# A change to a kernel

A Trainium2 kernel in raw Bass. Each change is traced through the code before it is run; then its result is given, and at the end why.

## The inputs

From the reference program:

~~~python
D_MODEL = 1024
BATCH = 1
SEQ = 1024
DEPTH = 1
DEC_BATCH = 8
DEC_SEQ = 8
PAST_LEN = 1024
PAGE_SIZE = 128
HEAD_DIM = 64
NSA_HEADS = 8
NSA_KV_HEADS = 2
NSA_GROUP = NSA_HEADS // NSA_KV_HEADS
CMP_BLOCK = 32
CMP_STRIDE = 16
CMP_HIDDEN = 2 * HEAD_DIM
SEL_BLOCK = 64
N_SELECT = 16
WINDOW = 512
FOX_HEADS = 8
N_BUCKETS = 32
MAX_DISTANCE = 128
D_FF = 2816
CONV_W = 3
PLE_DIM = 256
Q_BLOCK = 128
ALPHA = (2.0 * DEPTH) ** 0.25
BETA = (8.0 * DEPTH) ** -0.25
LN_EPS = 1e-5
NSA_Q_W = NSA_HEADS * HEAD_DIM
NSA_KV_W = NSA_KV_HEADS * HEAD_DIM
NSA_GATE_W = NSA_HEADS * 3
FOX_W = FOX_HEADS * HEAD_DIM
IN_SPLITS = (NSA_Q_W, 6 * NSA_KV_W, NSA_GATE_W, FOX_W, FOX_W, FOX_W, FOX_HEADS, D_MODEL, D_MODEL)
D_IN = sum(IN_SPLITS)
kernel_name = "hybrid_nsa_fox_decoder_step"
~~~

The reference program's inputs, by name, type and shape:

~~~text
x_prompt: float32 [1, 1024, 1024]
x_sample: float32 [8, 8, 1024]
p_prompt: float32 [1, 1, 1024, 256]
p_sample: float32 [1, 8, 8, 256]
cache_fox_kv: float32 [1, 80, 128, 2, 8, 64]
cache_fox_logf: float32 [1, 80, 128, 8]
cache_nsa_kv: float32 [1, 80, 128, 4, 2, 64]
state_nsa_win: float32 [1, 8, 512, 2, 2, 64]
state_ffn_conv: float32 [1, 8, 2, 2816]
page_table: int32 [8, 8]
w_in: float32 [1, 1024, 4896]
b_forget: float32 [1, 8]
nsa_cmp_pe: float32 [1, 2, 32, 64]
nsa_cmp_w1: float32 [1, 2, 32, 64, 128]
nsa_cmp_w2: float32 [1, 2, 128, 64]
rel_bias: float32 [32, 8]
w_branch_a: float32 [1, 512, 1024]
w_branch_b: float32 [1, 512, 1024]
w_out: float32 [1, 1024, 1024]
ln1_g: float32 [1, 1024]
ln1_b: float32 [1, 1024]
ln2_g: float32 [1, 1024]
ln2_b: float32 [1, 1024]
w_ffn_up: float32 [1, 1024, 2816]
w_ffn_gate: float32 [1, 1024, 2816]
ffn_conv_w: float32 [1, 3, 2816]
ffn_conv_b: float32 [1, 2816]
w_ffn_down: float32 [1, 2816, 1024]
w_ple: float32 [1, 256, 1024]
w_ple_gate: float32 [1, 1024, 1024]
~~~

## The kernel

This version passes the check below. Parts that the changes do not touch are left out, as marked.

~~~python
from contextlib import ExitStack
import concourse.bass as bass
from concourse import mybir
F32 = mybir.dt.float32
I32 = mybir.dt.int32
ALU = mybir.AluOpType
ACT = mybir.ActivationFunctionType
P = 128
D = 1024
KD = D // P
T = 1024
NREQ, TQ = 8, 8
PAST = 1024
PAGE = 128
NPAGE = PAST // PAGE
R = T + NREQ * TQ
NT = (R + P - 1) // P
RP = NT * P
NTP = T // P
HD = 64
NG, NKVH = 4, 2
FW = 512
CMP_N = (T - 32) // 16 + 1
# ... lines 24 to 30 left out
SCALE = HD ** -0.5
# ... lines 32 to 40 left out
BLOCKS = ((0, 512), (512, 512), (1024, R - T))
CMP, SLC, WIN, FOX = 0, 1, 2, 3
def split(w, n=512):
    return [(s, min(n, w - s)) for s in range(0, w, n)]
class Core:
    def __init__(self, nc, dram, ctx):
        self.nc, self.dram, self.ctx, self.live = nc, dram, ctx, []
        self.ps = ctx.enter_context(nc.psum_tensor("ps", [P, 8, 512], F32))
        self.bank = self.ps[:].rearrange("p b n -> p (b n)")
    def sems(self, *names):
        new = [self.nc.alloc_semaphore(name=n) for n in names]
        self.live += new
        return new
# ... lines 54 to 59 left out
def project_rows(k, keep, io):
    nc, ps, bank = k.nc, k.ps, k.bank
    with ExitStack() as local:
        def sb(name, shape):
            return local.enter_context(nc.sbuf_tensor(name, shape, F32))
# ... lines 65 to 70 left out
        weights_in = k.sems("w_kv4_in", "w_win_in", "w_fk_in", "w_fv_in")
        (const_in, x_in, x_free, x_turned, turned_a, turned_b, xT_stored, kv4_ready, win_ready,
         fk_ready, fv_ready, ff_ready, kv4_staged, win_staged, fk_staged, fv_staged, ff_staged, pool_copied,
         rows_stored, stage_free, fk_turned, fk_saved, keys_turned, keys_saved) = k.sems(
# ... lines 75 to 81 left out
        def _(sp):
# ... lines 83 to 87 left out
            with sp.Fori(0, NT) as i:
                sp.wait_ge(x_turned, 2 * i + 2)
                sp.dma_start(x_rows[:], io["x_all"][bass.ds((i + 1) * P, P), :]).then_inc(x_in, 16)
                rows = bass.ds(i * P, P)
                sp.wait_ge(kv4_staged, i + 1)
                sp.dma_start(io["o_nsa_kv"][rows, :], kv4[:]).then_inc(rows_stored, 16)
                sp.wait_ge(win_staged, i + 1)
                sp.dma_start(io["o_win_rows"][rows, :], win_gate[:, 0:256]).then_inc(rows_stored, 16)
                sp.wait_ge(fk_staged, i + 1)
                sp.dma_start(io["o_fox_kv"][rows, 0:FW], fk[:]).then_inc(rows_stored, 16)
                sp.wait_ge(fv_staged, i + 1)
                sp.dma_start(io["o_fox_kv"][rows, FW:2 * FW],
# ... lines 100 to 148 left out
        def _(dve):
            with dve.Fori(0, NT) as i:
# ... lines 151 to 164 left out
                nc.vector.tensor_copy(keep.keyT[:, :, bass.ds(i * P, P)],
                                      ps[:, 0, 0:2 * P].rearrange("p (c n) -> p c n", c=2)).then_inc(keys_saved, 1)
        @block.gpsimd
        def _(pool):
            pool.sem_inc(xT_stored, 1)
            pool.sem_inc(stage_free, 1)
            with pool.Fori(0, NT) as i:
# ... lines 172 to 175 left out
                nc.gpsimd.tensor_copy(keep.v_slc[:, bass.ds(i, 1), :],
                                      kv4[:, 384:512].rearrange("p (o n) -> p o n", o=1)).then_inc(pool_copied, 1)
                pool.wait_ge(win_staged, i + 1)
                nc.gpsimd.tensor_copy(keep.v_win[:, bass.ds(i, 1), :],
# ... lines 180 to 184 left out
                pool.sem_inc(stage_free, 1)
def bias_tile(io, h, masked, first, rows, width):
    row = io["bias_rows"][h if isinstance(h, int) else bass.ds(h, 1)]
    return bass.AP(row.tensor, row.offset + (NDIST if masked else 0) + DIST0 + first, [[2 * NDIST - 1, rows], [1, width]])
def forget_and_bias(k, keep, io):
    nc, ps, bank = k.nc, k.ps, k.bank
    with ExitStack() as local:
        def sb(name, shape):
            return local.enter_context(nc.sbuf_tensor(name, shape, F32))
        bf = sb("bf", [P, 8])
        z, neg_abs, e, ln, w, logf = (sb(n, [P, NT, 8]) for n in ("z", "neg_abs", "e_abs", "ln_w", "w1p", "logf_rows"))
        ones = sb("ones_scan", [8, T])
        neg_logf = sb("neg_logf", [8, T])
        neg_c = sb("neg_c", [8, T])
# ... lines 199 to 201 left out
        (bias_in, z_done, act_done, dve_step, logf_done, logf_stored, logf_turned, logfT_done, neg_done, table_set,
         table_ready, rev_done, rev_stored, toeplitz_done, sums_done, sums_stored) = k.sems(
# ... lines 204 to 253 left out
        def _(dve):
# ... lines 255 to 276 left out
            step(nc.vector.tensor_scalar(neg_logf[:], keep.logfT[:, 0:T], -1.0, None, ALU.mult))
            nc.vector.tensor_tensor_scan(neg_c[:], ones[:], neg_logf[:], 0.0, ALU.mult, ALU.add).then_inc(sums_done, 1)
def project_queries(k, keep, io):
    nc, ps, bank = k.nc, k.ps, k.bank
    with ExitStack() as local:
        w_nsa = local.enter_context(nc.sbuf_tensor("w_nsa", [P, KD, P], F32))
        w_fox = local.enter_context(nc.sbuf_tensor("w_fox", [P, KD, P], F32))
        wn_in, wf_in, nsa_ready, fox_ready, nsa_saved, fox_saved = k.sems(
# ... lines 285 to 288 left out
        def _(sp):
            with sp.Fori(0, NG) as g:
                sp.wait_ge(nsa_saved, g + 1)
                for kvh in range(NKVH):
                    sp.dma_start(w_nsa[:, :, kvh * HD:(kvh + 1) * HD],
                                 w_in[:, :, bass.ds(C_NQ + kvh * NG * HD + g * HD, HD)]).then_inc(wn_in, 16)
# ... lines 295 to 309 left out
        def _(act):
            act.sem_inc(nsa_saved, 1)
            with act.Fori(0, NG) as g:
                act.wait_ge(nsa_ready, g + 1)
                nc.scalar.activation(keep.qT[:, bass.ds(g, 1), :].rearrange("p o n -> p (o n)"), bank[:, 0:R],
                                     ACT.Copy, scale=SCALE).then_inc(nsa_saved, 1)
        @block.vector
        def _(dve):
            dve.sem_inc(fox_saved, 1)
            with dve.Fori(0, NG) as g:
                dve.wait_ge(fox_ready, g + 1)
                nc.vector.tensor_scalar(keep.qfT[:, bass.ds(g, 1), :].rearrange("p o n -> p (o n)"),
# ... lines 322 to 328 left out
class Compressor:
    def __init__(self, sb, tag):
        self.w1 = sb("cmp_w1" + tag, [P, 2, 16, P])
        self.w2 = sb("cmp_w2" + tag, [P, 2, HD])
# ... lines 333 to 348 left out
def compressed_kv(pe, cw, out):
    for h in range(2):
        pe.matmul(out[h * HD:(h + 1) * HD, 0:CMP_N], cw.w2[:, 0, :], cw.hid[:, 0, h, :], start=True, stop=True)
    for h in range(2):
        mm = pe.matmul(out[0:CMP_N, HD + h * HD:HD + (h + 1) * HD], cw.hid[:, 1, h, :], cw.w2[:, 1, :], start=True, stop=True)
    return mm
def compress_prompt(k, keep, io):
    nc, ps, bank = k.nc, k.ps, k.bank
    with ExitStack() as local:
        def sb(name, shape):
            return local.enter_context(nc.sbuf_tensor(name, shape, F32))
        cw = Compressor(sb, "_p")
        raw = sb("cmp_raw_p", [P, 4, 4, 2, HD])
        (cw_in, raw_in, pb_ready, pb_saved, raw_turned, rawT_a, rawT_b, hid_ready, hid_saved, kcvc_ready,
         kcvc_saved) = k.sems(
            "cw_in", "raw_in", "pb_ready", "pb_saved", "raw_turned", "rawT_a", "rawT_b", "hid_ready", "hid_saved",
            "kcvc_ready", "kcvc_saved")
        block = local.enter_context(nc.Block())
        @block.sync
        def _(sp):
            load_compressor(sp, io, cw, cw_in)
            src = io["o_nsa_kv"][0:T, 0:256].rearrange("(r q two) (c d) -> r two q c d", q=P, two=2, d=HD)
            for r in range(4):
                for par in range(2):
                    sp.dma_start(raw[:, r, :, par, :], src[r, par]).then_inc(raw_in, 16)
        @block.tensor
        def _(pe):
            pe.wait_ge(cw_in, 16 * COMPRESSOR_DMAS)
            position_bias(pe, cw, ps[:, 2, :]).then_inc(pb_ready, 1)
            pe.wait_ge(raw_in, 16 * 8)
            for c in range(4):
                if c >= 2:
                    pe.wait_ge((rawT_a, rawT_b)[c % 2], 1)
                for r in range(4):
                    mm = pe.transpose(ps[:, c % 2, r * P:(r + 1) * P], raw[:, r, c].rearrange("p t d -> p (t d)"), keep.ident[:])
                mm.then_inc(raw_turned, 1)
            pe.wait_ge(rawT_a, 2)
            pe.wait_ge(rawT_b, 2)
            hidden_layer(pe, cw, ps[:, 3, :]).then_inc(hid_ready, 1)
            pe.wait_ge(hid_saved, 2)
            compressed_kv(pe, cw, ps[:, 4, :]).then_inc(kcvc_ready, 1)
        @block.scalar
        def _(act):
            for c in (0, 2):
                act.wait_ge(raw_turned, c + 1)
                nc.scalar.copy(cw.rawT[:, c, :], ps[:, 0, :]).then_inc(rawT_a, 1)
            act.wait_ge(hid_ready, 1)
            act.wait_ge(pb_saved, 1)
            for kv in range(2):
                nc.scalar.activation(cw.hid[:, kv].rearrange("p h n -> p (h n)"),
                                     ps[:, 3, kv * 2 * CMP_N:(kv + 1) * 2 * CMP_N], ACT.Gelu_apprx_tanh,
                                     bias=cw.bias[:, kv:kv + 1]).then_inc(hid_saved, 1)
        @block.vector
        def _(dve):
            dve.wait_ge(pb_ready, 1)
            nc.vector.tensor_copy(cw.bias[:], ps[:, 2, 0:2]).then_inc(pb_saved, 1)
            for c in (1, 3):
                dve.wait_ge(raw_turned, c + 1)
                nc.vector.tensor_copy(cw.rawT[:, c, :], ps[:, 1, :]).then_inc(rawT_b, 1)
            dve.wait_ge(kcvc_ready, 1)
            nc.vector.tensor_copy(keep.kcT[:, 0:CMP_N], ps[:, 4, 0:CMP_N]).then_inc(kcvc_saved, 1)
            nc.vector.tensor_copy(keep.vc[0:CMP_N, :], ps[0:CMP_N, 4, HD:HD + P]).then_inc(kcvc_saved, 1)
class Unit:
    def __init__(self, n, i, half, branch):
        self.n, self.i, self.half, self.branch = n, i, half, branch
        self.group = 2 * i + half
        if branch == CMP:
            self.k0, self.width = 0, 8 * i + 7
        elif branch == WIN:
            t0 = max(0, i - WINDOW // P)
            self.k0, self.width = t0 * P, (i + 1 - t0) * P
        else:
            self.k0, self.width = 0, (i + 1) * P
        self.tiles = [(self.k0 // P + j, s, w) for j, (s, w) in enumerate(split(self.width, P))]
UNITS = [Unit(((i * 2 + half) * 4 + j), i, half, br)
         for i in range(NTP) for half in range(2) for j, br in enumerate((SLC, FOX, WIN, CMP))]
WIDE = [u for u in UNITS if len(u.tiles) > 4]
NU, NWIDE, NGROUP = len(UNITS), len(WIDE), 2 * NTP
def prompt_attention(k, keep, io):
    nc, ps, bank = k.nc, k.ps, k.bank
# ... lines 429 to 435 stand in the diff
        bias_win = sb("bias_win_sb", [P, 2, WINDOW + P])
        bias_fox = sb("bias_fox_sb", [P, 2, T])
        diag_fox = sb("diag_fox", [P, 2, NTP, P])
        causal = sb("causal", [P, P])
        probs = sb("probs", [P, 3, T])
        probsT = sb("probsT", [P, 8, P])
        nmax = sb("nmax", [P, 4, 2])
        sums = sb("sums", [P, 4, 4])
# ... lines 444 to 454 stand in the diff
            base = (u.n % 2) * 1024
            return bank[:, base + s:base + s + (u.width if w is None else w)]
        block = local.enter_context(nc.Block())
        @block.sync
        def _(sp):
            sp.dma_start(causal[:], io["c_causal"]).then_inc(mask_in, 16)
            sp.wait_ge(io["toeplitz_done"], 16 * 8)
            with sp.Fori(0, NG) as g:
                for half in range(2):
                    sp.dma_start(bias_slc[:, half, :], bias_tile(io, half * NG + g, False, P - T, P, T)).then_inc(bias_in, 16)
                    sp.dma_start(bias_win[:, half, :], bias_tile(io, half * NG + g, True, -WINDOW, P, WINDOW + P)).then_inc(bias_in, 16)
                    row = io["neg_sums"][bass.ds(2 * g + half, 1), :]
                    sp.dma_start(bias_fox[:, half, :], bass.AP(row.tensor, row.offset, [[0, P], [1, T]])).then_inc(bias_in, 16)
                sp.wait_ge(outT_saved, NTP * g + NTP)
                sp.sem_inc(sp_passed, 1)
# ... lines 470 to 485 stand in the diff
                                            causal[:].rearrange("p (o n) -> p o n", o=1).broadcast_to([P, NTP, P]),
                                            ALU.add).then_inc(diag_ready, 1)
                for n in range(NGROUP):
                    i, half = n // 2, n % 2
                    o = out[:, i % 2, :, half, :]
                    pool.wait_ge(scaled, NGROUP * g + n + 1)
                    nc.gpsimd.tensor_tensor(o[:, CMP], o[:, CMP], o[:, SLC], ALU.add).then_inc(comb_step, 1)
                    pool.wait_ge(comb_step, NGROUP * g + n + 2)
                    nc.gpsimd.tensor_tensor(o[:, CMP], o[:, CMP], o[:, WIN], ALU.add).then_inc(combined, 1)
                pool.wait_ge(outT_saved, NTP * g + NTP)
# ... lines 496 to 504 stand in the diff
            def out_turned(g, i):
                pe.wait_ge(combined, NGROUP * g + 2 * i + 2)
                for j, br in enumerate((CMP, FOX)):
                    mm = pe.transpose(ps[:, 5, j * P:(j + 1) * P],
# ... lines 509 to 515 stand in the diff
                    n = NU * g + u.n
                    if u.n in wide_no and u.n % 8 == 4:
                        pe.wait_ge(outT_saved, NTP * g + u.i)
                    pe.wait_ge(probs_ready, n + 1)
                    pe.sem_inc(pe_passed, 1)
                    for j, (kt, s, w) in enumerate(u.tiles):
                        mm = pe.transpose(ps[0:w, 4 + j // 4, (j % 4) * P:(j % 4 + 1) * P],
                                          probs[:, u.n % 3, s:s + w], keep.ident[:])
                        if j == min(3, len(u.tiles) - 1):
                            mm.then_inc(turned0, 1)
                        elif j == len(u.tiles) - 1:
                            mm.then_inc(turned1, 1)
                    if u.n + 2 < NU:
                        scores(UNITS[u.n + 2])
                    pe.wait_ge(probsT0, n + 1)
                    if u.n in wide_no:
# ... lines 532 to 542 stand in the diff
                        out_turned(g, u.i - 1)
                out_turned(g, NTP - 1)
                pe.wait_ge(outT_saved, NTP * g + NTP)
        @block.vector
        def _(dve):
            def logits(g, u):
                dve.wait_ge(scores_ready, NU * g + u.n + 1)
                dve.sem_inc(dve_passed, 1)
                dst = probs[:, u.n % 3, 0:u.width]
                if u.branch == FOX:
                    first = u.width - P
                    if first:
                        nc.vector.tensor_tensor_reduce(dst[:, 0:first], scores_psum(u, 0, first), bias_fox[:, u.half, 0:first],
                                                       -1.0, FLOOR, ALU.add, ALU.min, nmax[:, u.n % 4, 1:2]).then_inc(half_max, 1)
                        dve.wait_ge(half_max, (NTP - 1) * 2 * g + (u.i - 1) * 2 + u.half + 1)
                        dve.sem_inc(dve_passed, 1)
                    nc.vector.tensor_tensor_reduce(dst[:, first:], scores_psum(u, first, P), diag_fox[:, u.half, u.i, :],
                                                   -1.0, nmax[:, u.n % 4, 1:2] if first else FLOOR,
                                                   ALU.add, ALU.min, nmax[:, u.n % 4, 0:1]).then_inc(logits_ready, 1)
                    return
                if u.branch == SLC:
                    bias = bias_slc[:, u.half, T - u.width:T]
                elif u.branch == WIN:
                    bias = bias_win[:, u.half, WINDOW + P - u.width:WINDOW + P]
                else:
                    first = T - P + 31 - u.i * P
                    bias = bias_slc[:, u.half, first:first + 16 * (u.width - 1) + 1:16]
                nc.vector.tensor_tensor_reduce(dst, scores_psum(u), bias, -1.0, FLOOR, ALU.add, ALU.min,
                                               nmax[:, u.n % 4, 0:1]).then_inc(logits_ready, 1)
            def scale(g, n):
                i, half = n // 2, n % 2
                dve.wait_ge(pv_ready, NU * g + 4 * n + 4)
                base = 3 * NGROUP * g + 3 * n
                nc.vector.tensor_scalar(coef[:], sums[:, n % 4, :], TINY, None, ALU.max).then_inc(coef_step, 1)
                dve.wait_ge(coef_step, base + 1)
                nc.vector.reciprocal(coef[:], coef[:]).then_inc(coef_step, 1)
                dve.wait_ge(coef_step, base + 2)
                nc.vector.tensor_tensor(coef[:], coef[:], gate[:, i, half, :], ALU.mult).then_inc(coef_step, 1)
                dve.wait_ge(coef_step, base + 3)
# ... lines 582 to 593 stand in the diff
                for u in UNITS:
                    n = NU * g + u.n
                    dve.wait_ge(turned0, n + 1)
                    w, m = u.tiles[0][2], min(4, len(u.tiles))
                    nc.vector.tensor_copy(probsT[0:w, 0:m, :], ps[0:w, 4, 0:m * P].rearrange("p (j q) -> p j q", j=m)).then_inc(probsT0, 1)
                    if u.n + 2 < NU:
                        logits(g, UNITS[u.n + 2])
                    if u.n % 4 == 0 and u.n:
                        scale(g, u.group - 1)
                scale(g, NGROUP - 1)
        @block.scalar
        def _(act):
            def exps(g, u):
                act.wait_ge(logits_ready, NU * g + u.n + 1)
                p_ = probs[:, u.n % 3, 0:u.width]
                nc.scalar.activation(p_, p_, ACT.Exp, bias=nmax[:, u.n % 4, 0:1], scale=-1.0,
                                     accum_out=sums[:, u.group % 4, u.branch:u.branch + 1]).then_inc(probs_ready, 1)
            def save_out(g, i):
                act.wait_ge(outT_ready, NTP * g + i + 1)
                nc.scalar.copy(keep.qT[:, bass.ds(g, 1), i * P:(i + 1) * P].rearrange("p o n -> p (o n)"), ps[:, 5, 0:P])
# ... lines 614 to 620 stand in the diff
                    if u.n in wide_no:
                        act.wait_ge(turned1, NWIDE * g + wide_no[u.n] + 1)
                        m = len(u.tiles) - 4
                        nc.scalar.copy(probsT[:, 4:4 + m, :], ps[:, 5, 0:m * P].rearrange("p (j q) -> p j q", j=m)).then_inc(probsT1, 1)
                    if u.n + 2 < NU:
                        exps(g, UNITS[u.n + 2])
                    if u.n % 8 == 2 and u.i >= 1:
                        save_out(g, u.i - 1)
                save_out(g, NTP - 1)
def load_pages(sp, io, b, cache_pages, ids):
    return [sp.value_load(ids[0:1, bass.ds(b * NPAGE + p, 1)], min_val=0, max_val=cache_pages - 1) for p in range(NPAGE)]
def request_attention(k, keep, io):
    nc, ps, bank = k.nc, k.ps, k.bank
    KEYS = PAST + TQ
    with ExitStack() as local:
        def sb(name, shape, dt=F32):
            return local.enter_context(nc.sbuf_tensor(name, shape, dt))
        cw = Compressor(sb, "_r")
        ids = sb("page_ids", [1, NREQ * NPAGE], I32)
        k_fox, v_fox = sb("k_pages", [P, NPAGE, FW]), sb("v_pages", [P, NPAGE, FW])
        kv_slc = sb("slc_pages", [P, NPAGE, 2 * P])
        raw = sb("cmp_raw_r", [P, 4, 4, 2, HD])
        kv_win = sb("win_buf", [P, 4, 2 * P])
        logf_pages = sb("logf_pages", [P, NPAGE, 8])
        new_fox, new_nsa, new_win = sb("new_fox", [TQ, 2 * FW]), sb("new_nsa", [TQ, 512]), sb("new_win", [TQ, 2 * P])
        k_foxT, k_slcT, k_winT = sb("k_foxT", [P, 4, KEYS]), sb("k_slcT", [P, KEYS]), sb("k_winT", [P, WINDOW + TQ])
        q_nsa, q_fox = sb("q_nsa_r", [P, 64]), sb("q_fox_r", [P, 4 * 80])
        neg_c = sb("neg_c_r", [8, KEYS])
        one, zero = sb("one", [8, 1]), sb("zero", [64, 1])
        kcT, vc = sb("kcT_r", [P, 64]), sb("vc_r", [64, P])
        bias_slc, bias_win = sb("bias_slc_r", [64, KEYS]), sb("bias_win_r", [64, WINDOW + TQ])
        new_mask = sb("new_mask", [64, TQ])
        p_fox, p_win = sb("p_fox", [64, KEYS]), sb("p_win", [64, WINDOW + TQ])
        p_slc = p_fox
        p_cmp, p_cmp_n, p_cmp_g = sb("p_cmp", [64, 64]), sb("p_cmp_n", [64, 64]), sb("p_cmp_g", [64, 64])
        pT_fox, pT_win = sb("pT_fox", [P, 9, 64]), sb("pT_win", [P, 5, 64])
        pT_slc = pT_fox
        pT_cmp, pT_gated = sb("pT_cmp", [64, 64]), sb("pT_gated", [64, 64])
        overlap, same, spread = sb("overlap", [CMP_N, 17]), sb("same", [64, 64]), sb("spread", [8, 64])
        block_no, block_mask = sb("block_no", [64, 16]), sb("block_mask", [64, 16])
        importance, pick = sb("importance", [64, 17]), sb("pick", [64, 16])
        gates = sb("gates_r", [64, NREQ, 3])
        nmax, sums, coef = sb("nmax_r", [64, 4]), sb("sums_r", [64, 4]), sb("coef_r", [64, 4])
        (gate_rows_out, ready_in, cw_in, win_copied, early_in, late_in, queries_ready, neg_c_ready, dve_step, turned,
         act_saved, dve_saved, hid_ready, hid_saved, kcvc_ready, kcvc_saved, scores_ready, logits_ready, probs_ready,
         scaled, imp_ready, imp_saved, out_ready, out_saved, pb_ready, pb_saved, set_ready, dve_noted, pe_noted) = k.sems(
            "gate_rows_out", "ready_in", "cw_in_r", "win_copied", "early_in", "late_in", "queries_ready",
            "neg_c_ready", "dve_step_r", "turned_r", "act_saved", "dve_saved", "hid_ready_r", "hid_saved_r",
            "kcvc_ready_r", "kcvc_saved_r", "scores_ready_r", "logits_ready_r", "probs_ready_r", "scaled_r",
            "imp_ready", "imp_saved", "out_ready", "out_saved", "pb_ready_r", "pb_saved_r", "set_ready",
            "dve_noted", "pe_noted")
        TURNS = ["logf0", "logf1"] + [f"fox{p}" for p in range(8)] + [f"raw{c}" for c in range(4)] + [
            "fox_new", "slc0", "slc1", "slc_new", "win", "win_new", "p_fox", "p_fox_new", "p_cmp", "p_win",
            "p_gated", "p_win_new", "p_slc", "p_slc_new"]
        NTURN = len(TURNS)
        EARLY = TURNS.index("raw3") + 1
        F, W, C, S = 0, 1, 2, 3
        EARLY_DMAS, LATE_DMAS = 4 * NPAGE, 2 * NPAGE + 4
        row0 = T
        cache_pages = io["cache_fox_kv"].shape[1]
        block = local.enter_context(nc.Block())
        @block.sync
        def _(sp):
            sp.dma_start(ids[:], bass.AP(io["page_table"].tensor, 0, [[NREQ * NPAGE, 1], [1, NREQ * NPAGE]])).then_inc(gate_rows_out, 16)
            sp.dma_start(io["gate_rows"], keep.gates[0:64, NTP, :]).then_inc(gate_rows_out, 16)
            load_compressor(sp, io, cw, cw_in)
            sp.dma_start(io["o_win_sample"][:, 0:WINDOW - TQ, :],
                         io["state_nsa_win"][0].rearrange("b t k h d -> b t (k h d)")[:, TQ:WINDOW, :]).then_inc(win_copied, 16)
            sp.dma_start(io["o_win_sample"][:, WINDOW - TQ:WINDOW, :],
                         io["o_win_rows"][row0:R, :].rearrange("(b t) c -> b t c", t=TQ)).then_inc(win_copied, 16)
            for name, dst in (("c_newmask", new_mask), ("c_overlap", overlap), ("c_same", same), ("c_spread", spread),
                              ("c_block", block_no)):
                sp.dma_start(dst[:], io[name]).then_inc(ready_in, 16)
            for h in range(8):
                for w, dst, first, n in ((0, bias_slc, 0, KEYS), (1, bias_win, PAST - WINDOW, WINDOW + TQ)):
                    sp.dma_start(dst[h * 8:(h + 1) * 8, :], bias_tile(io, h, w, first - PAST, TQ, n)).then_inc(ready_in, 16)
            sp.wait_ge(gate_rows_out, 32)
            for h in range(8):
                sp.dma_start(gates[h * 8:(h + 1) * 8, :, :],
                             bass.AP(io["gate_rows"].tensor, h * 3, [[24, TQ], [24 * TQ, NREQ], [1, 3]])).then_inc(ready_in, 16)
            with sp.Fori(0, NREQ) as b:
                pages = load_pages(sp, io, b, cache_pages, ids)
                sp.wait_ge(turned, NTURN * b + EARLY)
                for p in range(NPAGE):
# ... lines 705 to 707 left out
                    sp.dma_start(k_fox[:, p, :], fox[:, 0, :]).then_inc(early_in, 16)
                    pairs = nsa[:, 0:256].rearrange("(q two) (c d) -> two q c d", two=2, d=HD)
# ... lines 710 to 712 left out
                rows = bass.ds(row0 + b * TQ, TQ)
                sp.dma_start(new_fox[:], io["o_fox_kv"][rows, :]).then_inc(late_in, 16)
                sp.dma_start(new_nsa[:], io["o_nsa_kv"][rows, :]).then_inc(late_in, 16)
                sp.dma_start(new_win[:], io["o_win_rows"][rows, :]).then_inc(late_in, 16)
                sp.dma_start(kv_win[:], io["state_nsa_win"][0, bass.ds(b, 1)].rearrange("o (j p) k h d -> p (o j) (k h d)", p=P)).then_inc(late_in, 16)
                for p in range(NPAGE):
# ... lines 719 to 721 left out
                    sp.dma_start(v_fox[:, p, :], fox[:, 1, :]).then_inc(late_in, 16)
            sp.wait_ge(win_copied, 32)
        @block.gpsimd
        def _(pool):
            for t in (q_nsa, q_fox):
# ... lines 727 to 730 left out
        def _(pe):
            pe.sem_inc(turned, NTURN)
            pe.sem_inc(out_ready, 2)
# ... lines 734 to 738 left out
            with pe.Fori(0, NREQ) as b:
# ... lines 740 to 742 left out
                def turn(name, items):
                    n = state["n"]
                    assert TURNS[n] == name
                    if n >= 2:
                        saved(n - 2)
                        pe.sem_inc(pe_noted, 1)
                    for rows, cols, src in items:
                        kk = src.shape[0]
                        mm = pe.transpose(ps[0:rows, n % 2, cols[0]:cols[1]], src, keep.ident[0:kk, 0:kk])
# ... lines 752 to 754 left out
                for half in range(2):
                    turn(f"logf{half}", [(8, (j * P, (j + 1) * P), logf_pages[:, 4 * half + j, :]) for j in range(4)])
                for p in range(NPAGE):
                    turn(f"fox{p}", [(P, (c * P, (c + 1) * P), k_fox[:, p, c * P:(c + 1) * P]) for c in range(4)])
# ... lines 759 to 769 left out
                for s, w in split(KEYS):
                    for c in range(4):
                        pe.matmul(ps[0:64, 2 + s // 512, 0:w], q_fox[:, c * 64:(c + 1) * 64], k_foxT[:, c, s:s + w],
# ... lines 773 to 778 left out
                for half in range(2):
                    turn(f"slc{half}", [(P, (j * P, (j + 1) * P), kv_slc[:, 4 * half + j, 0:P]) for j in range(4)])
# ... lines 781 to 786 left out
                for s, w in split(WINDOW + TQ):
                    mm = pe.matmul(ps[0:64, 5 + s // 512, 0:w], q_nsa[:], k_winT[:, s:s + w], start=True, stop=True)
                mm.then_inc(scores_ready, 1)
                pe.matmul(ps[0:64, 7, 0:CMP_N], q_nsa[:], kcT[:, 0:CMP_N], start=True, stop=True).then_inc(scores_ready, 1)
                pe.wait_ge(logits_ready, 4 * b + F + 1)
                for s, w in split(KEYS):
                    mm = pe.matmul(ps[0:64, 2 + s // 512, 0:w], q_nsa[:], k_slcT[:, s:s + w], start=True, stop=True)
# ... lines 794 to 796 left out
                pe.wait_ge(scaled, 5 * b + 1)
# ... lines 798 to 802 left out
                for c in range(4):
                    for j in range(9):
                        kk = P if j < 8 else TQ
                        v = v_fox[:, j, c * P:(c + 1) * P] if j < 8 else new_fox[:, FW + c * P:FW + (c + 1) * P]
# ... lines 807 to 809 left out
                pe.wait_ge(scaled, 5 * b + 2)
                turn("p_cmp", [(CMP_N, (0, 64), p_cmp_n[:, 0:CMP_N])])
                saved(TURNS.index("p_cmp"))
                pe.sem_inc(pe_noted, 1)
                pe.matmul(ps[0:64, 7, 64:81], pT_cmp[0:CMP_N, :], overlap[:], start=True, stop=True).then_inc(imp_ready, 1)
                pe.wait_ge(imp_saved, b + 1)
                pe.sem_inc(pe_noted, 1)
                pe.matmul(ps[0:64, 7, 96:113], same[:], importance[:], start=True, stop=True).then_inc(imp_ready, 1)
                pe.wait_ge(scaled, 5 * b + 4)
# ... lines 819 to 821 left out
                pe.wait_ge(scaled, 5 * b + 5)
# ... lines 823 to 826 left out
                parts = [(vc[0:CMP_N, :], pT_gated[0:CMP_N, :])]
# ... lines 828 to 873 left out
        def _(dve):
            dve.sem_inc(out_saved, 2)
# ... lines 876 to 878 left out
            with dve.Fori(0, NREQ) as b:
# ... lines 880 to 889 left out
                def logits(j, dst, scores, bias):
                    dve.wait_ge(scores_ready, 4 * b + j + 1)
                    dve.sem_inc(dve_noted, 1)
# ... lines 893 to 901 left out
                tok = bass.ds(T + b * TQ, TQ)
                for h in range(2):
                    rows = slice(h * HD, (h + 1) * HD)
                    nc.vector.tensor_copy(q_nsa[rows, h * 32:(h + 1) * 32].rearrange("p (g t) -> p g t", t=TQ), keep.qT[rows, :, tok])
                    nc.vector.tensor_copy(q_fox[rows, :].rearrange("p (c x) -> p c x", c=4)[:, :, h * 8:h * 8 + 8],
                                          keep.qfT[rows, :, tok]).then_inc(queries_ready, 1)
# ... lines 908 to 920 left out
                nc.vector.tensor_copy(kcT[:, 0:CMP_N], ps[:, 6, 0:CMP_N]).then_inc(kcvc_saved, 1)
                nc.vector.tensor_copy(vc[0:CMP_N, :], ps[0:CMP_N, 6, HD:HD + P]).then_inc(kcvc_saved, 1)
# ... lines 923 to 928 left out
                nc.vector.tensor_scalar(p_fox[:], p_fox[:], coef[:, F:F + 1], None, ALU.mult).then_inc(scaled, 1)
                save("p_fox_new", pT_fox[0:TQ, 8, :], ps[0:TQ, 1, 0:64])
                over_sum(C)
                nc.vector.tensor_scalar(p_cmp_n[:, 0:CMP_N], p_cmp[:, 0:CMP_N], coef[:, C:C + 1], None, ALU.mult).then_inc(scaled, 1)
                dve.wait_ge(scaled, 5 * b + 2)
                nc.vector.tensor_scalar(p_cmp_g[:, 0:CMP_N], p_cmp_n[:, 0:CMP_N],
                                        gates[:, bass.ds(b, 1), CMP:CMP + 1].rearrange("p o j -> p (o j)"), None, ALU.mult).then_inc(scaled, 1)
                over_sum(W, WIN)
                nc.vector.tensor_scalar(p_win[:], p_win[:], coef[:, W:W + 1], None, ALU.mult).then_inc(scaled, 1)
                dve.wait_ge(out_ready, 2 * b + 3)
                dve.sem_inc(dve_noted, 1)
                for h in range(2):
                    rows = slice(h * HD, (h + 1) * HD)
                    ins = nc.vector.tensor_copy(keep.qfT[rows, :, tok],
                                                ps[rows, 5, 0:64].rearrange("p (c x) -> p c x", c=4)[:, :, h * 8:h * 8 + 8])
# ... lines 944 to 960 left out
                over_sum(S, SLC)
                nc.vector.tensor_scalar(p_slc[:], p_slc[:], coef[:, S:S + 1], None, ALU.mult).then_inc(scaled, 1)
                save("p_slc_new", pT_slc[0:TQ, 8, :], ps[0:TQ, 1, 0:64])
                dve.wait_ge(out_ready, 2 * b + 4)
                dve.sem_inc(dve_noted, 1)
                for h in range(2):
                    rows = slice(h * HD, (h + 1) * HD)
                    ins = nc.vector.tensor_copy(keep.qT[rows, :, tok],
                                                ps[rows, 6, h * 32:(h + 1) * 32].rearrange("p (g t) -> p g t", t=TQ))
                ins.then_inc(out_saved, 1)
                assert state["n"] == STEPS
def merge_branches(k, keep, io):
    nc, ps, bank = k.nc, k.ps, k.bank
    with ExitStack() as local:
        def sb(name, shape):
            return local.enter_context(nc.sbuf_tensor(name, shape, F32))
# ... lines 977 to 980 left out
        w_there = k.sems("merge_w0_in", "merge_w1_in")
        products, sig_done, half_done, merged = k.sems("merge_products", "merge_sig", "merge_half", "merged_done")
        w_in = io["w_in"][0].rearrange("(k p) f -> p k f", p=P)
        w_a = io["w_branch_a"][0].rearrange("(h g d) f -> h d g f", h=NKVH, d=HD)
# ... lines 985 to 987 left out
        def _(sp):
            with sp.Fori(0, KD // 2) as c2:
                for e in range(2):
                    cols = bass.ds((2 * c2 + e) * P, P)
# ... lines 992 to 994 left out
                    for h in range(NKVH):
                        sp.dma_start(w_branch[e][h * HD:(h + 1) * HD, 0], w_a[h][:, :, cols]).then_inc(w_there[e], 16)
                    sp.dma_start(w_branch[e][:, 1], w_b[:, :, cols]).then_inc(w_there[e], 16)
        @block.tensor
        def _(pe):
            with pe.Fori(0, KD // 2) as c2:
                for e in range(2):
                    pe.wait_ge(w_there[e], 80 * c2 + 80)
                    for b, (t0, n) in enumerate(BLOCKS):
                        j = 3 * e + b
                        pe.wait_ge(merged, 6 * c2 + j + 5)
                        for side, o in ((0, keep.qT), (1, keep.qfT)):
# ... lines 1007 to 1022 left out
        def _(dve):
            dve.sem_inc(merged, 6)
# ... lines 1025 to 1035 left out
def add_product(k, io, tag, weights, kk, src, res):
    nc, ps, bank = k.nc, k.ps, k.bank
    with ExitStack() as local:
        w = [local.enter_context(nc.sbuf_tensor(f"w_{tag}{e}", [P, kk, P], F32)) for e in range(2)]
        w_there = k.sems(f"{tag}_w0_in", f"{tag}_w1_in")
        product, added = k.sems(f"{tag}_product", f"{tag}_added")
# ... lines 1042 to 1061 left out
        def _(dve):
            dve.sem_inc(added, 6)
# ... lines 1064 to 1070 left out
def normalise(k, io, tag, gain, shift, r):
    nc, ps, bank = k.nc, k.ps, k.bank
    with ExitStack() as local:
        def sb(name, shape):
            return local.enter_context(nc.sbuf_tensor(f"{tag}_{name}", shape, F32))
# ... lines 1076 to 1078 left out
        set_up, gs_in, mean_ready, centred, squared, var_ready, std_done, rstd_done, scaled, done = k.sems(*(
            f"{tag}_{x}" for x in ("set_up", "gs_in", "mean_ready", "centred", "squared", "var_ready", "std_done",
                                   "rstd_done", "scaled", "done")))
# ... lines 1082 to 1105 left out
        def _(act):
# ... lines 1107 to 1120 left out
            for b, (t0, n) in enumerate(BLOCKS):
                for c in range(KD):
                    if c % 2 == 0:
                        act.wait_ge(scaled, PARTS * b + c // 2 + 1)
# ... lines 1125 to 1127 left out
        def _(dve):
# ... lines 1129 to 1133 left out
            for b, (t0, n) in enumerate(BLOCKS):
# ... lines 1135 to 1138 left out
                for q in range(PARTS):
                    x = r[:, 2 * q:2 * q + 2, t0:t0 + n]
                    nc.vector.tensor_tensor(x, x, rstd[:, b:b + 1, 0:n].broadcast_to([P, 2, n]), ALU.mult).then_inc(scaled, 1)
def gated_ffn(k, keep, io):
    nc, ps, bank = k.nc, k.ps, k.bank
    x = keep.xT
    TAIL = 2 + 2 * NREQ
    with ExitStack() as local:
        def sb(name, shape):
            return local.enter_context(nc.sbuf_tensor(name, shape, F32))
        w_ug = [sb(f"w_ug{e}", [P, 2, KD, P]) for e in range(2)]
        up = [sb(f"up{e}", [P, 2 + T]) for e in range(2)]
# ... lines 1151 to 1158 left out
        w_there = k.sems("ug_w0_in", "ug_w1_in")
        (taps_in, prev_in, prev_turned, prevT_saved, zeroed, chunk_set, products, up_saved, conv_step, conv_ready,
         gelu_done, h_done, tail_set, tail_turned, tail_saved, tail_out,
         pool_noted) = k.sems(
# ... lines 1163 to 1169 left out
        def _(sp):
# ... lines 1171 to 1174 left out
            with sp.Fori(0, NFF // 2) as c2:
                for e in range(2):
                    cols = bass.ds((2 * c2 + e) * P, P)
                    sp.wait_ge(h_done, 6 * c2 + 3 * e + 3)
                    sp.dma_start(w_ug[e][:, 0], w_up[:, :, cols]).then_inc(w_there[e], 16)
                    sp.dma_start(w_ug[e][:, 1], w_gate[:, :, cols]).then_inc(w_there[e], 16)
# ... lines 1181 to 1185 left out
        def _(pool):
            for e in range(2):
                nc.gpsimd.memset(up[e][:, 0:2], 0.0).then_inc(zeroed, 1)
            pool.sem_inc(tail_set, 4)
            pool.wait_ge(prevT_saved, 1)
            pool.wait_ge(taps_in, 64)
            with pool.Fori(0, NFF // 2) as c2:
# ... lines 1193 to 1197 left out
                for e in range(2):
                    pool.wait_ge(up_saved, 6 * c2 + 3 * e + 3)
                    pool.wait_ge(tail_turned, 2 * c2 + e + 1)
                    pool.sem_inc(pool_noted, 1)
                    nc.gpsimd.tensor_copy(tail[e][:, 0:2], up[e][:, T:T + 2]).then_inc(tail_set, 1)
                    nc.gpsimd.tensor_copy(tail[e][:, 2:TAIL].rearrange("p (b r) -> p b r", r=2), up_r[e][:, :, TQ:TQ + 2]).then_inc(tail_set, 1)
        @block.tensor
        def _(pe):
            pe.sem_inc(tail_turned, 2)
# ... lines 1207 to 1226 left out
        def _(act):
            act.wait_ge(prev_turned, 1)
            nc.scalar.copy(prevT[:].rearrange("p c r -> p (c r)"), ps[:, 6, 0:16 * NFF]).then_inc(prevT_saved, 1)
            act.sem_inc(tail_saved, 1)
# ... lines 1231 to 1253 left out
        def _(dve):
            dve.sem_inc(h_done, 6)
            with dve.Fori(0, NFF // 2) as c2:
                for j in range(6):
# ... lines 1258 to 1261 left out
                    if j % 3 < 2:
                        rows = [up[e][:, t0 + a:t0 + a + n] for a in range(3)]
                        c = conv[:, j % 3, 0:n]
                    else:
                        rows = [up_r[e][:, :, a:a + TQ] for a in range(3)]
                        c = conv[:, 2, 0:n].rearrange("p (b t) -> p b t", t=TQ)
                    base = 12 * c2 + 2 * j
                    nc.vector.tensor_scalar(c, rows[0], cur[e][:, 0:1], cur[e][:, 3:4], ALU.mult, ALU.add).then_inc(conv_step, 1)
                    dve.wait_ge(conv_step, base + 1)
                    nc.vector.scalar_tensor_tensor(out=c, in0=rows[1], scalar=cur[e][:, 1:2], in1=c, op0=ALU.mult, op1=ALU.add).then_inc(conv_step, 1)
                    dve.wait_ge(conv_step, base + 2)
                    nc.vector.scalar_tensor_tensor(out=c, in0=rows[2], scalar=cur[e][:, 2:3], in1=c, op0=ALU.mult, op1=ALU.add).then_inc(conv_ready, 1)
# ... lines 1274 to 1276 left out
def layer_output(k, keep, io):
    nc, ps, bank = k.nc, k.ps, k.bank
    x = keep.xT
    KP = PLE // P
    with ExitStack() as local:
        def sb(name, shape):
            return local.enter_context(nc.sbuf_tensor(name, shape, F32))
# ... lines 1284 to 1289 left out
        rows = [sb(f"y_rows{e}", [P, NT, P]) for e in range(2)]
        w_there = k.sems("ple_w0_in", "ple_w1_in")
        (p_in, p_turned, p_saved, products, sig_done, half_done, y_done, y_turned, rows_saved, rows_free, stored0, stored1) = k.sems(
# ... lines 1293 to 1299 left out
        def _(sp):
            sp.dma_start(p_rows[:], io["p_all"].rearrange("(i p) f -> p i f", p=P)).then_inc(p_in, 16)
            with sp.Fori(0, KD // 2) as c2:
                for e in range(2):
                    cols = bass.ds((2 * c2 + e) * P, P)
                    sp.wait_ge(y_done, 6 * c2 + 3 * e + 3)
                    sp.dma_start(w_g[e][:], wg[:, :, cols]).then_inc(w_there[e], 16)
                    sp.dma_start(w_p[e][:], wp[:, :, cols]).then_inc(w_there[e], 16)
        @block.gpsimd
        def _(pool):
            pool.sem_inc(rows_free, 2)
            with pool.Fori(0, KD // 2) as c2:
                for e in range(2):
                    cols = bass.ds((2 * c2 + e) * P, P)
                    pool.wait_ge(rows_saved, 4 * c2 + 2 * e + 4)
                    pool.dma_start(io["o_y"][0:T, cols].rearrange("(i p) f -> p i f", p=P), rows[e][:, 0:NTP, :]).then_inc(stored[e], 16)
                    pool.dma_start(io["o_y"][T:R, cols], rows[e][0:R - T, NTP, :]).then_inc(stored[e], 16)
                for e in range(2):
                    pool.wait_ge(stored[e], 32 * c2 + 32)
                    pool.sem_inc(rows_free, 1)
        @block.tensor
        def _(pe):
            pe.sem_inc(y_turned, 2)
# ... lines 1323 to 1348 left out
        def _(act):
# ... lines 1350 to 1352 left out
            act.sem_inc(rows_saved, 2)
            with act.Fori(0, KD // 2) as c2:
                for e in range(2):
# ... lines 1356 to 1361 left out
                    nc.scalar.copy(rows[e][:, 0:NTP, :], ps[:, 4:6, :].rearrange("p b (i f) -> p (b i) f", i=4)).then_inc(rows_saved, 1)
                    nc.scalar.copy(rows[e][0:R - T, NTP, :], ps[0:R - T, 6, 0:P]).then_inc(rows_saved, 1)
        @block.vector
        def _(dve):
            dve.sem_inc(y_done, 6)
# ... lines 1367 to 1378 left out
def hybrid_nsa_fox_step(nc, io):
    with ExitStack() as ctx:
        k = Core(nc, io, ctx)
        keep = Keep()
        io["rev"] = k.scratch("rev_dram", (8, 2 * NDIST))
        io["bias_rows"] = k.scratch("bias_rows", (8, P, 2 * NDIST))
        io["neg_sums"] = k.scratch("neg_sums", (8, T))
        io["gate_rows"] = k.scratch("gate_rows", (NREQ * TQ, 24))
        def sb(stack, name, shape):
            return stack.enter_context(nc.sbuf_tensor(name, shape, F32))
        keep.ident = sb(ctx, "ident", [P, P])
        keep.logfT = sb(ctx, "logfT", [8, RP])
        keep.gates = sb(ctx, "gates", [P, NT, 24])
        keep.xT = sb(ctx, "xT", [P, KD, RP])
        mixers = ctx.enter_context(ExitStack())
        keep.qT = sb(mixers, "qT", [P, NG, R])
        keep.qfT = sb(mixers, "qfT", [P, 4, R])
        with ExitStack() as early:
            keep.fkT = sb(early, "fkT", [P, 4, RP])
            keep.keyT = sb(early, "keyT", [P, 2, RP])
            keep.v_slc = sb(early, "v_slc", [P, NT, P])
            keep.v_win = sb(early, "v_win", [P, NT, P])
# ... lines 1401 to 1405 left out
            keep.kcT = sb(early, "kcT", [P, 64])
            keep.vc = sb(early, "vc", [64, P])
# ... lines 1408 to 1411 left out
        keep.mergedT = sb(mixers, "mergedT", [P, KD, R])
# ... lines 1413 to 1443 left out
    same = ((row[:, None] // 32 == row[None, :] // 32) & (row[:, None] % 8 == row[None, :] % 8)).astype(np.float32)
# ... lines 1445 to 1451 left out
def kernel(**inputs):
# ... lines 1453 to 1456 left out
    def rows(a, b, n):
        a, b = a.reshape(T, -1), b.reshape(NREQ * TQ, -1)
        return np.concatenate([a, b, np.zeros((n - R, a.shape[1]), a.dtype)])
    given["x_all"] = rows(given.pop("x_prompt"), given.pop("x_sample"), RP + P)
    given["p_all"] = rows(given.pop("p_prompt"), given.pop("p_sample"), RP)
# ... lines 1462 to 1472 left out
    return (
        o["y"][:T].reshape(1, T, D), o["y"][T:].reshape(NREQ, TQ, D),
        o["fox_kv"][:T].reshape(1, 1, T, 2, 8, HD), o["fox_kv"][T:R].reshape(1, NREQ, TQ, 2, 8, HD),
        o["logf"][:T].reshape(1, 1, T, 8), o["logf"][T:R].reshape(1, NREQ, TQ, 8),
        o["nsa_kv"][:T].reshape(1, 1, T, 4, 2, HD), o["nsa_kv"][T:R].reshape(1, NREQ, TQ, 4, 2, HD),
        o["win_rows"][T - WINDOW:T].reshape(1, 1, WINDOW, 2, 2, HD),
        o["win_sample"].reshape(1, NREQ, WINDOW, 2, 2, HD),
        o["conv_prompt"].reshape(1, 1, 2, DFF), o["conv_sample"].reshape(1, NREQ, 2, DFF),
    )
~~~

## The check

Each version is built for the chip and then run in the instruction-level simulator with its race detector on. The run must end, and the outputs must be finite and agree with the reference within bounds. A version can fail by a data race, a semaphore race, a deadlock, NaN or inf, wrong values, a read of memory that it has not written, or a refusal by the build. The simulator fills memory that was never written with NaN and refuses most reads of bytes that still belong to an earlier tile.

## Change 1, to the kernel above

~~~diff
--- before.py
+++ after.py
@@ -429,7 +429,7 @@
     with ExitStack() as local:
         def sb(name, shape):
             return local.enter_context(nc.sbuf_tensor(name, shape, F32))
-        q_nsa, q_fox, k_fox = sb("q_nsa", [P, T]), sb("q_fox", [P, T]), sb("k_fox", [P, T])
+        q_nsa, q_fox, k_fox = sb("q_nsa", [P, 2, T]), sb("q_fox", [P, 2, T]), sb("k_fox", [P, T])
         v_fox = sb("v_fox", [P, NTP, P])
         gate = sb("gate", [P, NTP, 2, 4])
         bias_slc = sb("bias_slc_sb", [P, 2, T])
@@ -444,11 +444,12 @@
         coef = sb("coef", [P, 4])
         out = sb("out_rows", [P, 2, 4, 2, HD])
         (mask_in, bias_in, head_ready, scores_ready, half_max, logits_ready, probs_ready, turned0, turned1,
-         probsT0, probsT1, pv_ready, scaled, coef_step, combined, comb_step, outT_ready, outT_saved, diag_ready, pe_passed, dve_passed, sp_passed) = k.sems(
+         probsT0, probsT1, pv_ready, scaled, coef_step, combined, comb_step, outT_ready, outT_saved, diag_ready, pe_passed, dve_passed, sp_passed, pool_passed) = k.sems(
             "mask_in", "head_bias_in", "head_ready", "scores_ready", "half_max", "logits_ready", "probs_ready",
             "turned0", "turned1", "probsT0", "probsT1", "pv_ready", "scaled", "coef_step", "combined", "comb_step",
             "outT_ready", "outT_saved", "diag_ready", "pe_passed", "dve_passed",
-            "sp_passed")
+            "sp_passed", "pool_passed")
+        HEADS_IN = 10
         wide_no = {u.n: j for j, u in enumerate(WIDE)}
         DIAG0 = next(u.n for u in UNITS if u.branch == FOX)
         def scores_psum(u, s=0, w=None):
@@ -470,16 +471,24 @@
         @block.gpsimd
         def _(pool):
             nc.gpsimd.memset(gate[:], 1.0).then_inc(comb_step, 1)
+            for q in (q_nsa, q_fox):
+                nc.gpsimd.memset(q[:], 0.0).then_inc(head_ready, 1)
             pool.wait_ge(comb_step, 1)
             pool.wait_ge(mask_in, 16)
             per = 1 + NGROUP
             with pool.Fori(0, NG) as g:
-                nc.gpsimd.tensor_copy(q_nsa[:], keep.qT[:, bass.ds(g, 1), 0:T].rearrange("p o n -> p (o n)")).then_inc(head_ready, 1)
                 for half in range(2):
                     nc.gpsimd.tensor_copy(gate[:, :, half, 0:3], keep.gates[:, 0:NTP, bass.ds(half * 12 + g * 3, 3)]).then_inc(head_ready, 1)
-                nc.gpsimd.tensor_copy(q_fox[:], keep.qfT[:, bass.ds(g, 1), 0:T].rearrange("p o n -> p (o n)")).then_inc(head_ready, 1)
                 nc.gpsimd.tensor_copy(k_fox[:], keep.fkT[:, bass.ds(g, 1), 0:T].rearrange("p o n -> p (o n)")).then_inc(head_ready, 1)
                 nc.gpsimd.tensor_copy(v_fox[:], keep.fv[:, 0:NTP, bass.ds(g * P, P)]).then_inc(head_ready, 1)
+                for half in range(2):
+                    pool.wait_ge(head_ready, 8 * g + HEADS_IN - 4 + 2 * half)
+                    pool.sem_inc(pool_passed, 1)
+                    rows = slice(half * HD, (half + 1) * HD)
+                    for q, kept in ((q_nsa, keep.qT), (q_fox, keep.qfT)):
+                        nc.gpsimd.tensor_copy(q[rows, half, :], kept[rows, bass.ds(g, 1), 0:T].rearrange("p o n -> p (o n)")).then_inc(head_ready, 1)
+                pool.wait_ge(head_ready, 8 * g + HEADS_IN)
+                pool.sem_inc(pool_passed, 1)
                 pool.wait_ge(bias_in, 96 * g + 96)
                 for half in range(2):
                     nc.gpsimd.tensor_tensor(diag_fox[:, half], bias_fox[:, half, :].rearrange("p (i n) -> p i n", i=NTP),
@@ -496,9 +505,8 @@
         @block.tensor
         def _(pe):
             def scores(u):
-                rows = slice(u.half * HD, (u.half + 1) * HD)
-                q = (q_fox if u.branch == FOX else q_nsa)[rows, u.i * P:(u.i + 1) * P]
-                keys = {CMP: keep.kcT[rows], SLC: keep.keyT[rows, 0], WIN: keep.keyT[rows, 1], FOX: k_fox[rows]}[u.branch]
+                q = (q_fox if u.branch == FOX else q_nsa)[:, u.half, u.i * P:(u.i + 1) * P]
+                keys = {CMP: keep.kcT, SLC: keep.keyT[:, 0], WIN: keep.keyT[:, 1], FOX: k_fox}[u.branch]
                 for s, w in split(u.width):
                     mm = pe.matmul(scores_psum(u, s, w), q, keys[:, u.k0 + s:u.k0 + s + w], start=True, stop=True)
                 mm.then_inc(scores_ready, 1)
@@ -509,7 +517,7 @@
                                       out[:, i % 2, br].rearrange("p h d -> p (h d)"), keep.ident[:])
                 mm.then_inc(outT_ready, 1)
             with pe.Fori(0, NG) as g:
-                pe.wait_ge(head_ready, 6 * g + 6)
+                pe.wait_ge(head_ready, 8 * g + HEADS_IN)
                 scores(UNITS[0])
                 scores(UNITS[1])
                 for u in UNITS:
@@ -532,11 +540,10 @@
                         pe.wait_ge(probsT1, NWIDE * g + wide_no[u.n] + 1)
                     if u.n % 4 == 0 and u.group >= 2:
                         pe.wait_ge(scaled, NGROUP * g + u.group - 1)
-                    o = ps[:, 6 + u.half, u.branch * HD:(u.branch + 1) * HD]
-                    cols = slice(u.half * HD, (u.half + 1) * HD)
+                    o = ps[:, 6 + u.half, u.branch * P:(u.branch + 1) * P]
                     for j, (kt, s, w) in enumerate(u.tiles):
-                        v = (keep.vc[0:w, cols] if u.branch == CMP
-                             else {SLC: keep.v_slc, WIN: keep.v_win, FOX: v_fox}[u.branch][:, kt, cols])
+                        v = (keep.vc[0:w, :] if u.branch == CMP
+                             else {SLC: keep.v_slc, WIN: keep.v_win, FOX: v_fox}[u.branch][:, kt, :])
                         mm = pe.matmul(o, probsT[0:w, j, :], v, start=(j == 0), stop=(j == len(u.tiles) - 1))
                     mm.then_inc(pv_ready, 1)
                     if u.n % 8 == 2 and u.i >= 1:
@@ -582,12 +589,12 @@
                 if i >= 2:
                     dve.wait_ge(outT_ready, NTP * g + i - 1)
                 nc.vector.tensor_tensor(out[:, i % 2, :, half, :],
-                                        ps[:, 6 + half, 0:256].rearrange("p (b d) -> p b d", b=4),
+                                        ps[:, 6 + half, :].rearrange("p (b h d) -> p b h d", b=4, h=2)[:, :, half, :],
                                         coef[:].rearrange("p (b o) -> p b o", o=1).broadcast_to([P, 4, HD]),
                                         ALU.mult).then_inc(scaled, 1)
             with dve.Fori(0, NG) as g:
                 dve.wait_ge(bias_in, 96 * g + 96)
-                dve.wait_ge(head_ready, 6 * g + 6)
+                dve.wait_ge(head_ready, 8 * g + HEADS_IN)
                 dve.wait_ge(diag_ready, 2 * g + 2)
                 logits(g, UNITS[0])
                 logits(g, UNITS[1])
@@ -614,7 +621,7 @@
                 nc.scalar.copy(keep.qfT[:, bass.ds(g, 1), i * P:(i + 1) * P].rearrange("p o n -> p (o n)"),
                                ps[:, 5, P:2 * P]).then_inc(outT_saved, 1)
             with act.Fori(0, NG) as g:
-                act.wait_ge(head_ready, 6 * g + 6)
+                act.wait_ge(head_ready, 8 * g + HEADS_IN)
                 exps(g, UNITS[0])
                 exps(g, UNITS[1])
                 for u in UNITS:
~~~

### Trace

1. The diff, hunk by hunk.
   - (a) `q_nsa` and `q_fox` grow from `[P, T]` to `[P, 2, T]`.
   - (b) Semaphore `pool_passed` and constant `HEADS_IN = 10` are new.
   - (c) Pool adds two memsets that increment `head_ready`. The two whole-tile q copies are replaced by four half-partition copies behind waits on `head_ready`.
   - (d) `scores` uses all 128 partitions of q and keys.
   - (e) The PE wait becomes `8 * g + HEADS_IN`.
   - (f) The PV output becomes 128 columns per branch in bank 6 + half, and v takes all 128 columns.
   - (g) `scale` reads the bank as (b h d) and picks `half`. The DVE wait changes.
   - (h) The ACT wait changes.

2. Space for (a). Bytes per partition of the printed kept tensors:
   - ident 512, logfT 4608, gates 864, xT 36864: 42848.
   - qT and qfT at 4·1088·4 = 17408 each: 77664.
   - fkT 18432, keyT 9216, v_slc and v_win 4608 each: 114528.
   - kcT 256 and vc 512: 115296.
   - `keep.fv` is allocated in a left-out line. Its use `[:, 0:NTP, ds(g*P,P)]` over four g implies about 9·512·4 = 18432: 133728.

   The attention phase after the change:
   - q tensors 16384, k_fox 4096, v_fox 4096, gate 256, bias_slc 8192, bias_win 5120, bias_fox 8192, diag_fox 8192, causal 512, probs 12288, probsT 4096, nmax/sums/coef 112, out 4096: 75632.

   The total is 209360. The Trainium skill's SBUF page gives 224 KiB less 16 KiB of descriptor scratch, about 208 KiB. That leaves about 3,500 bytes. Padding of the small tiles costs tens of bytes. Any further kept tensor in lines 1401 to 1405 is not visible, so a small space risk remains, but the printed lines fit.

3. Count `head_ready` for (c). The memsets give 2.
   - g = 0: two gate copies, k_fox and v_fox bring 6. The half 0 wait is 0 + 10 - 4 + 0 = 6. Two copies bring 8. The half 1 wait is 10 - 4 + 2 = 8. Two more bring 10, and the closing wait is 10.
   - g = 1: four copies bring 14, with waits 14, 16 and 18.
   - g = 3: it starts at 26. The waits are 30, 32 and 34, and the end count is 34 = 24 + 10.

   Every wait asks for exactly the sum of all increments issued before it, so none starves and none can be met with an earlier write outstanding.

4. Do the q copies race with the memsets? The GPSIMD page warns that consecutive Pool instructions are not a barrier between cores. The first q copy follows a wait for 6. That count needs both memset increments and the four copies, so the zeros have landed. In a later g the same rows are rewritten after further waits. Closed by `pool.wait_ge(head_ready, 8 * g + HEADS_IN - 4 + 2 * half)`.

5. Could `head_ready` be advanced for g + 1 while a consumer still stands at the wait of g? Pool ends each trip with `pool.wait_ge(outT_saved, NTP * g + NTP)`. The last `outT_saved` comes from ACT's `save_out(g, 7)`. It needs PE's `out_turned`, which needs `combined`, hence `scaled` from DVE. All three consumers are past their waits of g. The q, k_fox and v_fox tiles are likewise free: all score and PV matmuls precede the final transpose, and PE matmuls complete in order; gate is read by DVE before `scaled`. All three consumer waits were changed to the same expression, and no consumer keeps `6 * g + 6`.

6. Are the zero halves really zero, and in the right place? The copies write `q[0:64, 0, :]` and `q[64:128, 1, :]`. Nothing writes `q[64:128, 0]` or `q[0:64, 1]` after the memset, in any g. Both sides of each copy are `[64, 1024]` and start at the same partition, 0 or 64, in SBUF and fp32, which Pool may access. The source `kept` is read before ACT overwrites the same g, because ACT waits for the full 8g + 10.

7. For (d), the stationary operand is `q[:, half, i*128:(i+1)*128]`, `[128,128]`. The keys are `[128, w]` with w ≤ 512. The sum over 128 partitions adds zero times the other head's keys, so those must be finite.
   - `keyT` is saved for all 128 partitions over all NT tiles.
   - `k_fox` is copied whole.
   - `kcT` columns 0:63 come from `ps[:, 4, 0:CMP_N]`, where `compressed_kv` writes both 64-partition halves. The largest CMP width is 8·7 + 7 = 63, so column 63 is never read.

   No NaN can enter as 0·NaN. The result equals the old 64-row product. Each score chunk still stays in one bank: the base is 0 or 1024 floats and s is 0 or 512.

8. For (f), branch b takes columns 128b to 128b + 127. FOX is 3, so it ends at 511 and four branches fill the 2 KiB bank exactly.
   - `v_slc[:, kt, :]`, `v_win` and `v_fox` slices are `[128, 128]`. Non-CMP widths are multiples of 128, so w = 128 there.
   - `keep.vc[0:w, :]` has w from 7 to 63, all written, in `[64, 128]`.

   Does a branch's `start=True` hurt the earlier branches in the same bank? The PSUM page says `first_mm` clears bits over the whole bank and not data. The groups run one after another: SLC is finished before FOX starts, and so on. Finished sums stay and nobody accumulates onto them. The bits therefore do no harm.

9. Reuse of the bank. Group 2 (i = 1, half 0) rewrites bank 6 and at its first unit waits for `scaled` ≥ 16g + 1, the scale of group 0. Group 15 waits for 16g + 14, the scale of group 13, the previous user of bank 7. Groups 0 and 1 of the next g follow the `outT_saved` wait. While DVE scales group n, PE works on the other bank. The wider output creates no new overlap with bank 5 or with the score banks 0 to 3.

10. For (g), `ps[:, 6 + half, :]` is 512 = 4·2·64. `[:, :, half, :]` gives `[128, 4, 64]` at columns 128b + 64·half. V columns in v_slc, v_win, vc and v_fox are ordered head half first, so column block `half` belongs to the same head as q's half. The target `out[:, i % 2, :, half, :]` is also `[128, 4, 64]`, and coef broadcasts alike. DVE has one PSUM input here. All four branches are written, since `pv_ready` 4n + 4 is required.

11. Does moving the q copies after k_fox and v_fox close a cycle? Pool's new waits are on its own completed work only. `diag_ready` follows `bias_in`, which SP issues after its own `toeplitz_done` wait and, from g = 1 on, after the `outT_saved` wait of the previous trip. `pool_passed` is only incremented and never waited on. `comb_step` is still 1 from the gate memset, so its later thresholds hold. One more semaphore is small. How Core recycles them is in left-out lines.

12. Weighing. The riskiest new access is PE's read of the full 128 partitions of q, where half must be zero. It is closed by the memsets counted into `head_ready`, the waits at 6 and 8, and the consumers' 8g + 10. The other new reads, the other halves of the keys and of v, are written. What remains is the space margin of about 3.4 KiB, with a few allocation lines unseen. The forecast is a pass.

Verdict before the run: it passes the check (chance of passing: 88 in 100).

### Result

The version passed the check.

## Why change 1 passed

A near version failed with a data race:

~~~text
RaceCondition: Serialization hazard (Pool instruction with Q7 core 4 writing SBUF partitions 64-79 then Pool instruction with Q7 core 0 writing SBUF partitions 64-79): the earlier instruction is Pool instruction #43 and engine Pool is only synchronized with Pool instructions through #42 when the current instruction issues; two Q7 cores both reading, or both writing, the same 16 SBUF partitions at the same time can corrupt data and hang the Pool engine (seen on trn2 hardware). Make the Pool engine wait for the earlier instruction's completion before it issues the current one.
Earlier instruction:
[cut]
~~~

From that version to this one:

~~~diff
--- before.py
+++ after.py
@@ -445,10 +445,10 @@
         out = sb("out_rows", [P, 2, 4, 2, HD])
         (mask_in, bias_in, head_ready, scores_ready, half_max, logits_ready, probs_ready, turned0, turned1,
-         probsT0, probsT1, pv_ready, scaled, coef_step, combined, comb_step, outT_ready, outT_saved, diag_ready, pe_passed, dve_passed, sp_passed) = k.sems(
+         probsT0, probsT1, pv_ready, scaled, coef_step, combined, comb_step, outT_ready, outT_saved, diag_ready, pe_passed, dve_passed, sp_passed, pool_passed) = k.sems(
             "mask_in", "head_bias_in", "head_ready", "scores_ready", "half_max", "logits_ready", "probs_ready",
             "turned0", "turned1", "probsT0", "probsT1", "pv_ready", "scaled", "coef_step", "combined", "comb_step",
             "outT_ready", "outT_saved", "diag_ready", "pe_passed", "dve_passed",
-            "sp_passed")
-        HEADS_IN = 12
+            "sp_passed", "pool_passed")
+        HEADS_IN = 10
         wide_no = {u.n: j for j, u in enumerate(WIDE)}
         DIAG0 = next(u.n for u in UNITS if u.branch == FOX)
@@ -473,6 +473,5 @@
             nc.gpsimd.memset(gate[:], 1.0).then_inc(comb_step, 1)
             for q in (q_nsa, q_fox):
-                nc.gpsimd.memset(q[HD:P, 0, :], 0.0).then_inc(head_ready, 1)
-                nc.gpsimd.memset(q[0:HD, 1, :], 0.0).then_inc(head_ready, 1)
+                nc.gpsimd.memset(q[:], 0.0).then_inc(head_ready, 1)
             pool.wait_ge(comb_step, 1)
             pool.wait_ge(mask_in, 16)
@@ -480,10 +479,15 @@
             with pool.Fori(0, NG) as g:
                 for half in range(2):
+                    nc.gpsimd.tensor_copy(gate[:, :, half, 0:3], keep.gates[:, 0:NTP, bass.ds(half * 12 + g * 3, 3)]).then_inc(head_ready, 1)
+                nc.gpsimd.tensor_copy(k_fox[:], keep.fkT[:, bass.ds(g, 1), 0:T].rearrange("p o n -> p (o n)")).then_inc(head_ready, 1)
+                nc.gpsimd.tensor_copy(v_fox[:], keep.fv[:, 0:NTP, bass.ds(g * P, P)]).then_inc(head_ready, 1)
+                for half in range(2):
+                    pool.wait_ge(head_ready, 8 * g + HEADS_IN - 4 + 2 * half)
+                    pool.sem_inc(pool_passed, 1)
                     rows = slice(half * HD, (half + 1) * HD)
                     for q, kept in ((q_nsa, keep.qT), (q_fox, keep.qfT)):
                         nc.gpsimd.tensor_copy(q[rows, half, :], kept[rows, bass.ds(g, 1), 0:T].rearrange("p o n -> p (o n)")).then_inc(head_ready, 1)
-                    nc.gpsimd.tensor_copy(gate[:, :, half, 0:3], keep.gates[:, 0:NTP, bass.ds(half * 12 + g * 3, 3)]).then_inc(head_ready, 1)
-                nc.gpsimd.tensor_copy(k_fox[:], keep.fkT[:, bass.ds(g, 1), 0:T].rearrange("p o n -> p (o n)")).then_inc(head_ready, 1)
-                nc.gpsimd.tensor_copy(v_fox[:], keep.fv[:, 0:NTP, bass.ds(g * P, P)]).then_inc(head_ready, 1)
+                pool.wait_ge(head_ready, 8 * g + HEADS_IN)
+                pool.sem_inc(pool_passed, 1)
                 pool.wait_ge(bias_in, 96 * g + 96)
                 for half in range(2):
~~~

Pool counts Q7 cores from the operand's start partition. A full tile such as `v_fox[:]` has core 4 on partitions 64-79, but the half 1 copy into `q[rows, half, :]` starts at 64, so core 0 takes them. The message gives the rule: two cores both reading, or both writing, the same 16 partitions need a wait for completion.

`pool.wait_ge(head_ready, 8 * g + HEADS_IN - 4 + 2 * half)` supplies it. At g = 0 it asks for 6 (two memsets, two gate copies, `k_fox`, `v_fox`), then 8 after the half 0 pair. The closing wait for 10 stands before the full-width `diag_fox` work. At g = 3 the three values are 30, 32 and 34.

The near version wrote `memset(q[HD:P, 0, :], 0.0)` straight after the full `memset(gate[:], 1.0)`, with no wait between. That is likely the reported pair, core 4 then core 0 on 64-79. It also put a full gate copy directly before the half 1 q copies, which is the same kind of hazard. The passing version uses `memset(q[:], 0.0)`, whose core map matches the gate memset's, moves the full copies first and waits at each change of start partition.

On a chip. No chip run of this version is shown, and a pass in the simulator leaves that open.

The trace in hindsight. The forecast was right. Steps 3 and 4 decided it: the counts 6, 8 and 10 are exact sums, and step 4 cited the Pool page's warning that consecutive instructions are no barrier. The reason stayed partial. Step 4 asked only about memset against copy, and step 6 noted the starts at 0 and 64 without seeing that start 64 puts core 0 where core 4 works in full tiles. The closing wait's role before `diag_fox` was not named.

No step of it fails. The space estimate in step 2 took `keep.fv` from left-out lines, and step 11 left the recycling of semaphores open; the build and run settle both for this version.

To carry over. When a Pool kernel gains operands that start at partition 64 beside full 128-partition ones, check for a completion wait at every switch between the two starts, writes after writes and disjoint columns included.
